# A change to a kernel

A Trainium2 kernel in Tile for eight cores. Each change is traced through the code before it is run; then its result is given, and at the end why.

## The inputs

From the reference program:

~~~python
D_MODEL = 1024
BATCH = 1
SEQ = 256
DEPTH = 2
CHUNK = 64
N_MIXERS = 2
LRU_WIDTH = D_MODEL
LRU_BLOCKS = 8
LRU_BLOCK = LRU_WIDTH // LRU_BLOCKS
CONV_WIDTH = 4
LRU_C = 8.0
FOX_HEADS = 16
FOX_HEAD_DIM = D_MODEL // FOX_HEADS
Q_BLOCK = 2 * CHUNK
D_FF = 7 * D_MODEL // 2
N_EXPERTS = 8
TOP_K = 2
RMS_EPS = 1e-6
N_LRU = (DEPTH + 1) // 2
N_FOX = DEPTH // 2
N_DENSE = (DEPTH + 1) // 2
N_MOE = DEPTH // 2
kernel_name = "hybrid_rglru_fox_moe_trunk"
_drawn_inputs = setup_float32
def setup_float32(seed: int = 0) -> dict:
    key = jax.random.key(0)
    ks = jax.random.split(key, 24)
    f32 = jnp.float32
    nrm = lambda k, shape, s: jax.random.normal(k, shape, f32) * s
    D = D_MODEL
    u = jax.random.uniform(ks[8], (N_LRU, LRU_WIDTH), f32, minval=0.9, maxval=0.999)
    a0 = u ** (1.0 / LRU_C)
    log_lambda = jnp.log(a0) - jnp.log1p(-a0)
    return {
        "x": nrm(ks[0], (BATCH, SEQ, D), 1.0),
        "norm_mix": 1.0 + nrm(ks[1], (DEPTH, D), 0.01),
        "norm_ffn": 1.0 + nrm(ks[2], (DEPTH, D), 0.01),
        "lru_w_in": nrm(ks[3], (N_LRU, D, 2 * LRU_WIDTH), D ** -0.5),
        "lru_conv_w": nrm(ks[4], (N_LRU, CONV_WIDTH, LRU_WIDTH), CONV_WIDTH ** -0.5),
        "lru_conv_b": nrm(ks[5], (N_LRU, LRU_WIDTH), 0.01),
        "lru_w_a": nrm(ks[6], (N_LRU, LRU_BLOCKS, LRU_BLOCK, LRU_BLOCK), LRU_BLOCK ** -0.5),
        "lru_b_a": nrm(ks[7], (N_LRU, LRU_WIDTH), 0.01),
        "lru_w_x": nrm(ks[9], (N_LRU, LRU_BLOCKS, LRU_BLOCK, LRU_BLOCK), LRU_BLOCK ** -0.5),
        "lru_b_x": nrm(ks[10], (N_LRU, LRU_WIDTH), 0.01),
        "lru_log_lambda": log_lambda,
        "lru_w_out": nrm(ks[11], (N_LRU, LRU_WIDTH, D), LRU_WIDTH ** -0.5),
        "fox_w_in": nrm(ks[12], (N_FOX, D, 4 * D + FOX_HEADS), D ** -0.5),
        "fox_b_f": jax.random.uniform(ks[13], (N_FOX, FOX_HEADS), f32, minval=1.0, maxval=6.0),
        "fox_q_gain": 1.0 + nrm(ks[14], (N_FOX, FOX_HEAD_DIM), 0.01),
        "fox_k_gain": 1.0 + nrm(ks[15], (N_FOX, FOX_HEAD_DIM), 0.01),
        "fox_w_out": nrm(ks[16], (N_FOX, D, D), D ** -0.5),
        "ffn_w_gate": nrm(ks[17], (N_DENSE, D, D_FF), D ** -0.5),
        "ffn_w_up": nrm(ks[18], (N_DENSE, D, D_FF), D ** -0.5),
        "ffn_w_down": nrm(ks[19], (N_DENSE, D_FF, D), D_FF ** -0.5),
        "moe_router": nrm(ks[20], (N_MOE, D, N_EXPERTS), D ** -0.5),
        "moe_w_gate": nrm(ks[21], (N_MOE, N_EXPERTS, D, D_FF), D ** -0.5),
        "moe_w_up": nrm(ks[22], (N_MOE, N_EXPERTS, D, D_FF), D ** -0.5),
        "moe_w_down": nrm(ks[23], (N_MOE, N_EXPERTS, D_FF, D), D_FF ** -0.5),
    }
def setup_float32(seed=0):
    import zlib
    import numpy as np
    out = dict(_drawn_inputs(seed))
    spreads = {}
    factors = {'lru_b_a': 8.0, 'lru_b_x': 4.031, 'fox_q_gain': 4.012, 'fox_k_gain': 4.042}
    for name, (base, spread) in spreads.items():
        noise = np.random.default_rng([zlib.crc32(name.encode()), seed]).standard_normal(out[name].shape)
        drawn = base * np.exp(spread * noise) if base else spread * noise
        out[name] = __import__('jax').numpy.asarray(drawn.astype(out[name].dtype))
    for name, factor in factors.items():
        out[name] = (out[name] * factor).astype(out[name].dtype)
    return out
def setup_inputs():
    return {k: jnp.asarray(v).astype(jnp.bfloat16) for k, v in setup_float32(0).items()}
~~~

## The kernel

This version passes the check below. Parts that the changes do not touch are left out, as marked.

~~~python
from concourse import mybir
from concourse.masks import make_identity
import concourse.bass as bass
import concourse.dve_ops as dve_ops
BF = mybir.dt.bfloat16
F32 = mybir.dt.float32
HF = mybir.dt.float16
ACTF = mybir.ActivationFunctionType
ALU = mybir.AluOpType
AX = mybir.AxisListType
ALLC = ("core_a", "core_b", "hbm")
G = [list(range(8))]
# ... lines 13 to 34 left out
def kernel(tc, ins, outs):
    nc = tc.nc
    S, D, FF, E = 256, 1024, 448, 8
    FT, FP = 4, 112
    bulk_dmas = []
    def bulk(out, in_, depth=4):
        i = nc.sync.dma_start(out=out, in_=in_)
        if len(bulk_dmas) >= depth:
            tc.add_manual_dep(i.ins, bulk_dmas[-depth].ins.name,
                              mybir.DependencyInfo(mybir.DependencyClass.Sync, mybir.DependencyReason.DATA),
                              reason="keep the DMA queue short")
        bulk_dmas.append(i)
# ... lines 47 to 49 left out
    with (
        tc.sbuf_pool(name="const", bufs=1) as cp,
        tc.sbuf_pool(name="moea", bufs=1) as ma,
        tc.psum_pool(name="ps", bufs=8) as pp,
    ):
        fp = early.enter_context(tc.sbuf_pool(name="ffnw", bufs=1))
        wp = early.enter_context(tc.sbuf_pool(name="wts", bufs=1))
        ap0 = early.enter_context(tc.sbuf_pool(name="act", bufs=1))
# ... lines 58 to 61 left out
        NOSYNC = mybir.DependencyInfo(mybir.DependencyClass.NoSync, mybir.DependencyReason.DATA)
        def act(*args, **kw):
            i = nc.scalar.activation(*args, **kw)
            if act_state["pending"] is not None:
                tc.add_manual_dep(i.ins, act_state["pending"].ins.name, NOSYNC, reason="table set")
                act_state["pending"] = None
            act_state["last"] = i
            return i
        def table(name):
            p = nc.scalar.preload_act_table_set(name)
# ... lines 72 to 77 stand in the diff
            @staticmethod
            def tile(shape, dt, name, tag=None):
                n = mybir.dt.size(dt)
                for d in shape[1:]:
                    n *= d
                if n <= 512 or name.endswith("_r") or name == "x0s" or name == "dgc":
                    return ap0.tile(shape, dt, name=name, tag=tag or name)
                if n <= 1056:
                    return p1k.tile(shape, dt, name=name, tag="t1k")
                if n <= 2048:
                    return p2k.tile(shape, dt, name=name, tag="t2k")
                return p4k.tile(shape, dt, name=name, tag="t4k")
        def bank(name, dt=F32, n=512):
            return pp.tile([128, n], dt, name=name, tag="b")
        ident = cp.tile([128, 128], BF, name="ident")
        make_identity(nc, ident[:])
        xt = ap.tile([128, 2, D], BF, name="xt")
        for n in range(2):
            nc.sync.dma_start(out=xt[:, n], in_=ins["x"][0][n * 128 : n * 128 + 128, :])
        pid = nc.sync.partition_id()
        prm = ap0.tile([40, 128], BF, name="prm")
        prm0 = ap0.tile([16, 128], BF, name="prm0")
        nc.vector.memset(prm[:], 0.0)
        prm2 = ap0.tile([4, 128], BF, name="prm2")
        nc.scalar.dma_start(out=prm0[:], in_=ins["norm_mix"][:, :].rearrange("l (k p) -> (l k) p", p=128))
        nc.scalar.dma_start(out=prm[32:36, :], in_=ins["lru_conv_w"][0])
        for r, nm in ((36, "lru_conv_b"), (37, "lru_b_a"), (38, "lru_b_x"), (39, "lru_log_lambda")):
            nc.gpsimd.dma_start(out=prm[r : r + 1, :], in_=ins[nm][:, :])
        nc.gpsimd.dma_start(out=prm[16:18, :], in_=ins["norm_ffn"][:, :])
        w_in = wp.tile([128, 8, 2, 128], BF, name="w_in")
        for j in (1, 0):
            nc.sync.dma_start(
                out=w_in[:, :, j, :],
                in_=ins["lru_w_in"][0][:, bass.ds(pid * 128 + j * D, 128)].rearrange("(k p) c -> p k c", p=128))
        w_a = wp.tile([128, 2, 128], BF, name="w_a")
        nc.sync.dma_start(out=w_a[:, 0, :], in_=ins["lru_w_a"][0, 0])
        nc.sync.dma_start(out=w_a[:, 1, :], in_=ins["lru_w_x"][0, 0])
        wo1 = wp.tile([128, 8, 128], BF, name="wo1")
        for hk in range(2):
            bulk(wo1[:, hk * 4 : hk * 4 + 4], ins["lru_w_out"][0].rearrange("(k p) c -> p k c", p=128)[:, hk * 4 : hk * 4 + 4])
        xs = ap.tile([128, 2, 128], BF, name="xs")
        nc.sync.dma_start(out=xs[:], in_=ins["x"][0][:, bass.ds(pid * 128, 128)].rearrange("(n p) d -> p n d", p=128))
        wfg = fp.tile([128, 8, FF], BF, name="wfg")
        wfu = fp.tile([128, 8, FF], BF, name="wfu")
        for w, nm in ((wfg, "ffn_w_gate"), (wfu, "ffn_w_up")):
            for hk in range(4):
                bulk(w[:, hk * 2 : hk * 2 + 2, :],
                     ins[nm][0].rearrange("(k p) f -> p k f", p=128)[:, hk * 2 : hk * 2 + 2, :])
        wfd = fp.tile([FP, FT, D], BF, name="wfd")
        for hk in range(4):
            bulk(wfd[:, hk, :], ins["ffn_w_down"][0][hk * FP : hk * FP + FP, :])
        nc.sync.dma_start(out=prm2[0:1, :], in_=ins["norm_mix"][1:2, bass.ds(pid * 128, 128)])
        for r, nm in ((1, "fox_q_gain"), (2, "fox_k_gain")):
            for h in range(2):
                nc.gpsimd.dma_start(out=prm2[r : r + 1, h * 64 : h * 64 + 64], in_=ins[nm][:, :])
# ... lines 133 to 165 left out
        one128 = cp.tile([128, 128], BF, name="one128")
        nc.vector.memset(one128[:], 1.0)
        ustr = cp.tile([128, 128], BF, name="ustr")
# ... lines 169 to 171 left out
        iot = cp.tile([128, 512], HF, name="iot")
        nc.gpsimd.iota(iot[:], pattern=[[1, 512]], base=0, channel_multiplier=0, allow_small_or_imprecise_dtypes=True)
        ones1 = ap0.tile([128, 1], F32, name="ones1")
        nc.vector.memset(ones1[:], 1.0)
        identf = ap0.tile([128, 128], F32, name="identf")
        nc.vector.tensor_copy(identf[:], ident[:])
        epst = cp.tile([128, 1], F32, name="epst")
        nc.vector.memset(epst[:], EPS)
        tiny = ap0.tile([128, 1], F32, name="tiny")
        nc.vector.memset(tiny[:], 1e-30)
        WB = 2 * 7168 + 8192
        def load_expert(pool, e, off):
            wg = pool.tile([128, 8, FF], BF, name="wg%d" % e, offset=off)
            wu = pool.tile([128, 8, FF], BF, name="wu%d" % e, offset=off + 7168)
            wd = pool.tile([128, FT, D], BF, name="wd%d" % e, offset=off + 14336)
            nc.gpsimd.memset(wd[0:64, 3, :], 0.0)
            for w, nm in ((wg, "moe_w_gate"), (wu, "moe_w_up")):
                for hk in range(4):
                    bulk(w[:, hk * 2 : hk * 2 + 2, :],
                         ins[nm][0, e].rearrange("(k p) f -> p k f", p=128)[:, hk * 2 : hk * 2 + 2, :])
            src = ins["moe_w_down"][0, e]
            for hk in range(3):
                bulk(wd[:, hk, :], src[hk * 128 : hk * 128 + 128, :])
            bulk(wd[64:128, 3, :], src[384:448, :])
            return wg, wu, wd
        experts = [load_expert(ma, e, e * WB) for e in range(4)]
        def allgather(name, mine, small=None):
            every = ap.tile([128, 8, S], mine.dtype, name=name)
            shared = [every[:]]
            if small is not None:
                sev = ap.tile([128, 8, 2], F32, name=name + "_ss")
                shared.append(sev[:])
            with tc.collective(replica_groups=G, shared_outs=shared, sems=len(shared)) as cc:
                inc = cc.remote_dma_broadcast_einops(every[:], mine, remote_sem=cc.sems[0], repeat="R p f -> S p R f")
                if small is not None:
                    inc2 = cc.remote_dma_broadcast_einops(sev[:], small, remote_sem=cc.sems[1], repeat="R p f -> S p R f")
                cc.wait_inc(cc.sems[0], inc, acquire=[every[:]])
                if small is not None:
                    cc.wait_inc(cc.sems[1], inc2, acquire=[sev[:]])
            if small is None:
                return every
            return every, sev
        def local_ss(xr, name):
            sq = ap.tile([128, S], F32, name=name + "_sq")
            act(sq[:], xr, ACTF.Square)
            ps = bank(name + "_lss")
            for n in range(2):
                nc.tensor.matmul(ps[:, n : n + 1], lhsT=sq[:, n * 128 : n * 128 + 128], rhs=ones1[:], start=True, stop=True)
# ... lines 220 to 232 stand in the diff
            for n in range(2):
                nc.tensor.matmul(ps[:, n * 128 : n * 128 + 128], lhsT=rb[:, n], rhs=identf[:], start=True, stop=True)
            rs = ap.tile([128, S], F32, name=name + "_rs")
            nc.scalar.copy(rs[:], ps[:, 0:S])
            return rs
        def total(sev, name):
            ss = ap.tile([128, 2], F32, name=name + "_sst")
            nc.vector.tensor_reduce(ss[:], sev[:].rearrange("p r n -> p n r"), AX.X, ALU.add)
            return ss[:]
        def finish(name, ps, resid, residg, g):
            xg = ap.tile([128, S], HF, name=name + "_g")
# ... lines 244 to 250 stand in the diff
            nc.gpsimd.tensor_scalar(o[:], x[:], g, None, ALU.mult)
            return o
        def warm(b, n, src):
            for _ in range(n):
                nc.tensor.matmul(b[:, 0 : src.shape[-1]], lhsT=one128[:], rhs=src, start=True, stop=True)
        ss0 = ap.tile([128, 2], F32, name="ss0")
# ... lines 257 to 267 stand in the diff
            for kk in range(4):
                k = hk * 4 + kk
                for n in range(2):
                    nc.tensor.transpose(tp[:, kk * S + n * 128 : kk * S + n * 128 + 128], xt[:, n, k * 128 : k * 128 + 128], ident[:])
# ... lines 272 to 278 stand in the diff
        nc.vector.tensor_copy(pv[:], pps[:, 0:40])
        g_ffn0, g_ffn1 = pv[:, 16:17], pv[:, 17:18]
        dgc = ap.tile([128, 4, 128], BF, name="dgc")
        for j in range(4):
# ... lines 283 to 287 left out
        act(sp[:, 3:4], sp[:, 2:3], ACTF.Exp)
        act(sp[:, 4:5], sp[:, 3:4], ACTF.Ln, bias=1.0)
        table("exp_and_others")
        nc.vector.tensor_tensor(sp[:, 5:6], sp[:, 1:2], sp[:, 4:5], ALU.add)
        nsp4, psp4 = sp[:, 6:7], sp[:, 7:8]
        nc.vector.tensor_scalar(nsp4, sp[:, 5:6], -4.0, None, ALU.mult)
        nc.vector.tensor_scalar(psp4, sp[:, 5:6], 4.0, None, ALU.mult)
# ... lines 295 to 312 stand in the diff
        for j in range(2):
            nc.tensor.matmul(gp[:, j * S : j * S + S], lhsT=w_a[:, j, :], rhs=xcb[:], start=True, stop=True)
        y2 = ap.tile([128, S], F32, name="y2")
        nc.vector.tensor_tensor(y2[:], yy[:], yy[:], ALU.mult)
        nc.vector.tensor_scalar(y2[:], y2[:], 0.044715, 1.0, ALU.mult, ALU.add)
        nc.vector.tensor_tensor(y2[:], y2[:], yy[:], ALU.mult)
        th = ap.tile([128, 2, S], F32, name="th")
        for j in range(2):
            act(th[:, j], gp[:, j * S : j * S + S], ACTF.Tanh, bias=hb[:, j : j + 1], scale=0.5)
        tl = ap.tile([128, S], F32, name="tl")
        act(tl[:], th[:, 0], ACTF.Tanh, bias=psp4, scale=psp4)
        aa = ap.tile([128, S], F32, name="aa")
        act(aa[:], th[:, 0], ACTF.Exp, bias=nsp4, scale=nsp4)
        gy = ap.tile([128, S], F32, name="gy")
        act(gy[:], y2[:], ACTF.Tanh, scale=0.7978845608028654)
        table(LNEXP)
        gx = ap.tile([128, S], F32, name="gx")
        nc.vector.scalar_tensor_tensor(gx[:], th[:, 1], 1.0, xcb[:], ALU.add, ALU.mult)
        lv = ap.tile([128, S], F32, name="lv")
        nc.vector.tensor_tensor(lv[:], aa[:], aa[:], ALU.mult)
        nc.vector.scalar_tensor_tensor(lv[:], lv[:], 1.0, tl[:], ALU.add, ALU.mult)
        l1 = ap.tile([128, S], F32, name="l1")
        act(l1[:], lv[:], ACTF.Ln, bias=tiny[:])
        ml = ap.tile([128, S], F32, name="ml")
        act(ml[:], l1[:], ACTF.Exp, scale=0.5)
# ... lines 338 to 343 stand in the diff
        nc.vector.tensor_tensor(g1[:], hs[:], gy[:], ALU.mult)
        tps = bank("tps", BF, 1024)
        for n in range(2):
            nc.tensor.transpose(tps[:, n * 128 : n * 128 + 128], xs[:, n, :], ident[:])
        x0s = ap.tile([128, S], F32, name="x0s")
        nc.scalar.copy(x0s[:], tps[:, 0:S])
        x0g = scaled(x0s, g_ffn0, "x0g")
        pps = bank("pps", BF, 1024)
        nc.tensor.transpose(pps[:, 0:3], prm2[0:3], ident[0:3, 0:3])
        pv2 = ap.tile([128, 4], F32, name="pv2")
        nc.scalar.copy(pv2[:, 0:3], pps[:, 0:3])
        g_mix1 = pv2[:, 0:1]
        qg = ap.tile([128, 1], F32, name="qg")
        nc.gpsimd.tensor_scalar(qg[:], pv2[:, 1:2], 0.125, None, ALU.mult)
# ... lines 358 to 364 stand in the diff
        x1b, x1q, x1s = out_proj("x1", wo1, g1a, x0s, x0g, g_ffn0, g1[:])
# ... lines 366 to 372 stand in the diff
                for jj in range(2):
                    j = hj * 2 + jj
# ... lines 375 to 381 stand in the diff
        rs1b = rs1[0:FP].unsqueeze(1).broadcast_to([FP, 2, S])
        for hj in range(2):
            z = ap.tile([FP, 2, S], F32, name="z", tag="z%d" % hj)
            nc.vector.tensor_tensor(z[:], gps[hj][0:FP].rearrange("p (j t) -> p j t", j=2), rs1b, ALU.mult)
            sg = ap.tile([FP, 2, S], F32, name="sg", tag="sg%d" % hj)
            act(sg[:], z[:], ACTF.Silu)
            nc.vector.tensor_tensor(sg[:], sg[:], rs1b, ALU.mult)
            nc.vector.tensor_tensor(af[:, hj * 2 : hj * 2 + 2], ups[hj][0:FP].rearrange("p (j t) -> p j t", j=2), sg[:], ALU.mult)
        def rs_partials(name, banks, resid, residg, g):
            snd = ap.tile([128, 8, S], HF, name=name + "_snd")
            for i, b in enumerate(banks):
                dst = snd[:, 2 * i : 2 * i + 2].rearrange("p a t -> p (a t)")
                if i % 2 == 0:
                    nc.vector.tensor_copy(dst, b[:])
                else:
                    nc.scalar.copy(dst, b[:])
            rcv = ap.tile([128, 8, S], HF, name=name + "_rcv")
            with tc.collective(replica_groups=G, shared_outs=[rcv[:]], sems=1) as cc:
                (r,) = cc.sems
# ... lines 401 to 407 stand in the diff
        dbanks = [bank("fd") for _ in range(4)]
        for hj in range(2):
            for i, b in enumerate(dbanks):
                for a in range(2):
                    dt = 2 * i + a
                    for j in (2 * hj, 2 * hj + 1):
                        nc.tensor.matmul(b[:, a * S : a * S + S], lhsT=wfd[:, j, dt * 128 : dt * 128 + 128], rhs=af[:, j],
                                         start=(j == 0 and a == 0), stop=(j == FT - 1 and a == 1), skip_group_check=True)
        table(LNEXP)
        x2b, x2q, x2s = rs_partials("x2", dbanks, x1s, x1g, g_mix1)
        x2a, x2e = allgather("x2a", x2b[:], x2q[:])
        wrf = ap0.tile([128, E], F32, name="wrf")
        nc.gpsimd.tensor_scalar(wrf[:], wr[:], g_ffn1, None, ALU.mult)
        qz = ap.tile([128, 2, S], HF, name="qz", tag="qz")
        nc.gpsimd.memset(qz[:], 0.0)
# ... lines 423 to 429 stand in the diff
                                 start=(k == 0), stop=(k == 7))
        kp, qp = bank("kp"), bank("qp")
        for b, j in ((kp, 1), (qp, 0)):
            for k in range(8):
# ... lines 434 to 436 left out
        nc.vector.tensor_scalar(ev[:], ss2, EPS / D, EPS * EPS, ALU.mult, ALU.add)
        evb = ap.tile([128, 2, 128], BF, name="evb")
        nc.vector.tensor_copy(evb[:], ev[:].unsqueeze(2).broadcast_to([128, 2, 128]))
        rt, rb2 = rstd(ss2, "n2")
        fz = ap.tile([128, 2, 2], F32, name="fz")
        for n in range(2):
            nc.vector.scalar_tensor_tensor(fz[:, n], fgp[:, n * 2 : n * 2 + 2], rt[:, n : n + 1], bf2[:], ALU.mult, ALU.add)
# ... lines 444 to 447 left out
        act(fe[:], fa[:], ACTF.Exp)
        fl = ap.tile([128, 4], F32, name="fl")
        act(fl[:], fe[:], ACTF.Ln, bias=1.0)
# ... lines 451 to 457 left out
        nc.gpsimd.tensor_copy(lfb[:, 1], llo[:].unsqueeze(2).broadcast_to([128, 4, 128]))
        nc.vector.tensor_copy(lfb[:, 0], lhi[:].unsqueeze(2).broadcast_to([128, 4, 128]))
        nrm = {}
        for nm, b in (("k", kp), ("q", qp)):
            sq_ = ap.tile([128, S], F32, name=nm + "sq")
            act(sq_[:], b[:, 0:S], ACTF.Square)
            ssb = bank(nm + "ss")
# ... lines 465 to 469 left out
        for nm in ("k", "q"):
            ln_ = ap.tile([128, S], F32, name=nm + "ln")
            act(ln_[:], nrm[nm][:, 0:S], ACTF.Ln)
            rr[nm] = ap.tile([128, S], F32, name=nm + "rr")
            act(rr[nm][:], ln_[:], ACTF.Exp, scale=-0.5)
        table("exp_and_others")
        scb = [bank("sc%d" % qb) for qb in range(2)]
        for qb in range(2):
            for h in range(2):
                nk = (qb + 1) * 128
                o = scb[qb][:, h * S : h * S + nk]
                for n in range(qb + 1):
                    for hl in range(2):
                        nc.tensor.matmul(o[:, n * 128 : nk], lhsT=lfb[:, hl, n * 2 + h, :], rhs=ucum[:, n, n * 128 : nk],
                                         start=(h == 0 and n == 0 and hl == 0), stop=False, skip_group_check=True)
                nc.tensor.matmul(o[:, qb * 128 : nk], lhsT=ident[:], rhs=cmask[:], start=False, stop=False, skip_group_check=True)
        kn = ap.tile([128, S], HF, name="kn")
        nc.vector.scalar_tensor_tensor(kn[:], kp[:, 0:S], pv2[:, 2:3], rr["k"][:], ALU.mult, ALU.mult)
# ... lines 488 to 498 stand in the diff
                nc.tensor.matmul(vf[:, n * 128 : n * 128 + 128], lhsT=x2a[:, k, n * 128 : n * 128 + 128], rhs=wvf[:, k, 0:128],
                                 start=(k == 0), stop=(k == 7))
        rs2 = spread(rb2, "n2")
# ... lines 502 to 507 stand in the diff
        dg = ap.tile([128, 2, 2, 128], HF, name="dg")
        for qb in range(2):
            nk = (qb + 1) * 128
            scv = scb[qb][:].rearrange("p (h k) -> p h k", h=2)[:, :, 0:nk]
# ... lines 512 to 528 stand in the diff
        ptp = [bank("ptp0"), bank("ptp1")]
        slots = [(0, 0, 0), (0, 1, 0), (1, 0, 0), (1, 0, 1), (1, 1, 0), (1, 1, 1)]
        for i, (qb, h, kb) in enumerate(slots):
            b = ptp[0] if i < 2 else ptp[1]
            ii = i if i < 2 else i - 2
# ... lines 534 to 540 stand in the diff
            for c, (i, (_, h, kb)) in enumerate(mm):
                nc.tensor.matmul(oT[:, qb * 128 : qb * 128 + 128], lhsT=vz[:, kb, h, :], rhs=pT[:, i], start=(c == 0), stop=(c == len(mm) - 1))
        og = ap.tile([128, S], HF, name="og")
        nc.vector.scalar_tensor_tensor(og[:], gth[:], 1.0, oT[:, 0:S], ALU.add, ALU.mult)
# ... lines 545 to 594 stand in the diff
        nc.vector.tensor_tensor(M12[:].rearrange("p n s e -> p (n s) e"), iot[:, 0:8].unsqueeze(1).broadcast_to([128, 4, 8]),
                                i8f[:].rearrange("p n s -> p (n s)").unsqueeze(2).broadcast_to([128, 4, 8]), ALU.is_equal)
        M = cp.tile([128, 2, 8], BF, name="M")
        nc.vector.tensor_tensor(M[:], M12[:, :, 0], M12[:, :, 1], ALU.add)
        rps = mbk[5]
# ... lines 600 to 604 left out
        rk = cp.tile([128, 3, 8], F32, name="rk")
        nc.vector.tensor_copy(rk[:].rearrange("p a b -> p (a b)"), rps[:, 0:24])
        no = cp.tile([128, 2, 8], F32, name="no")
        nc.vector.tensor_scalar(no[:, 0], rk[:, 2], 1.0, None, ALU.max)
# ... lines 609 to 638 stand in the diff
        early.close()
        with tc.sbuf_pool(name="moeb", bufs=1, reuse_waits="tile") as mb:
            experts += [load_expert(mb, e, (e - 4) * WB) for e in range(4, 8)]
            ypk = ma.tile([128, 8, 768], BF, name="ypk", offset=0)
# ... lines 643 to 646 left out
            def onehot(e):
                Pe = cp.tile([128, 2, S], BF, name="Pe", tag="Pe%d" % (e % 2))
                for n in range(2):
                    o, i = Pe[:, n], iot[:, 0:S]
                    if e >= 2:
                        o, i = o.shape_from_register(s1["v"][e]), i.shape_from_register(s1["v"][e])
                    nc.vector.tensor_scalar(o, i, rkp[:, n, e : e + 1], rt3[:, n : n + 1], ALU.is_equal, ALU.mult)
                Pes[e] = Pe
            def gather(e, part):
                if part == 0:
                    hgs[e] = cp.tile([128, 8, S], BF, name="hg", tag="hg%d" % (e % 2))
                hg = hgs[e]
                for i in (2 * part, 2 * part + 1):
                    b = mbk[i % 2]
                    for kk in range(2):
                        k = 2 * i + kk
                        for n in range(2):
                            nc.tensor.matmul(b[:, kk * S : kk * S + S].shape_from_register(s1["t"][e]), lhsT=x3a[:, k, n, :],
                                             rhs=Pes[e][:, n, :].shape_from_register(s1["t"][e]), start=(n == 0), stop=(n == 1))
                    dst = hg[:, 2 * i : 2 * i + 2]
                    if i % 2 == 0:
                        nc.vector.tensor_copy(dst.shape_from_register(s2["v"][e]), two_d(b[:]).shape_from_register(s2["v"][e]))
                    else:
                        act(dst.shape_from_register(s2["s"][e]), two_d(b[:]).shape_from_register(s2["s"][e]), ACTF.Copy)
            FO = (0, 128, 256, 320)
            def gate_up(e, hj):
                wg, wu, _ = experts[e]
                if hj == 0:
                    ams[e] = cp.tile([128, FT, S], BF, name="am", tag="am%d" % (e % 2))
                am = ams[e]
                gpt, upt = mbk[2 + hj * 2], mbk[3 + hj * 2]
                for dst, w in ((gpt, wg), (upt, wu)):
                    for jj in range(2):
                        f0 = FO[hj * 2 + jj]
                        for k in range(8):
                            nc.tensor.matmul(dst[:, jj * S : jj * S + S].shape_from_register(s1["t"][e]), lhsT=w[:, k, f0 : f0 + 128],
                                             rhs=hgs[e][:, k, :].shape_from_register(s1["t"][e]), start=(k == 0), stop=(k == 7))
                sg = cp.tile([128, 2, S], BF, name="msg", tag="msg%d" % hj)
                act(sg[:].shape_from_register(s2["s"][e]), two_d(gpt[:]).shape_from_register(s2["s"][e]), ACTF.Silu)
                for jj in range(2):
                    nc.vector.custom_op(dve_ops.TENSOR_MUL_SAT, out=am[:, hj * 2 + jj].shape_from_register(s1["v"][e]),
                                        in0=upt[:, jj * S : jj * S + S].shape_from_register(s1["v"][e]),
                                        in1=sg[:, jj].shape_from_register(s1["v"][e]), s0=BIG, s1=-BIG)
            offs = {}
            def down(e, part):
                wd = experts[e][2]
# ... lines 693 to 699 stand in the diff
                            nc.tensor.matmul(b[:, a * S : a * S + S].shape_from_register(s1["t"][e]), lhsT=wd[:, j, dt * 128 : dt * 128 + 128],
                                             rhs=ams[e][:, j, :].shape_from_register(s1["t"][e]), start=(j == 0), stop=(j == FT - 1))
                    src = two_d(b[:])
                    if i % 2 == 0:
                        nc.vector.tensor_copy(ypk[:, 2 * i : 2 * i + 2, bass.ds(offs[e][0], S)], src)
                    else:
                        nc.scalar.copy(ypk[:, 2 * i : 2 * i + 2, bass.ds(offs[e][1], S)], src)
            CT = cp.tile([128, 2, 512], BF, name="CT")
            ct2 = cp.tile([128, 512], BF, name="ct2")
            C = cp.tile([128, 4, S], BF, name="C")
            def combine_weights():
                nc.vector.tensor_tensor(dv[:], m8[:, :, 1], m8[:, :, 0], ALU.subtract)
                nc.vector.tensor_tensor(dv[:], dv[:], rt3[:], ALU.mult)
                act(th2[:], dv[:], ACTF.Exp)
                table("silu_and_others")
                t21 = cp.tile([128, 2], F32, name="t21")
                nc.vector.tensor_scalar(t21[:], th2[:], 1.0, None, ALU.add)
                w12 = cp.tile([128, 2, 2], F32, name="w12")
                nc.vector.reciprocal(w12[:, :, 0], t21[:])
                nc.vector.tensor_tensor(w12[:, :, 1], w12[:, :, 0], th2[:], ALU.mult)
                sl = cp.tile([128, 2, 8], F32, name="sl")
                nc.vector.tensor_tensor(sl[:], rk[:, 0:2], no[:, 1:2].broadcast_to([128, 2, 8]), ALU.add)
                slm = cp.tile([128, 2, 2, 8], F32, name="slm")
                nc.vector.tensor_tensor(slm[:], M12[:], sl[:].unsqueeze(2).broadcast_to([128, 2, 2, 8]), ALU.mult)
                s12 = cp.tile([128, 2, 2], F32, name="s12")
                nc.vector.tensor_reduce(s12[:], slm[:], AX.X, ALU.add)
                for n in range(2):
                    nc.gpsimd.tensor_scalar(CT[:, n], iot[:], s12[:, n, 0:1], w12[:, n, 0:1], ALU.is_equal, ALU.mult)
                    nc.gpsimd.tensor_scalar(ct2[:], iot[:], s12[:, n, 1:2], w12[:, n, 1:2], ALU.is_equal, ALU.mult)
                    nc.gpsimd.tensor_tensor(CT[:, n], CT[:, n], ct2[:], ALU.add)
            def combine_matrix():
                for i in range(2):
                    b = mbk[i]
# ... lines 733 to 736 left out
                                             start=True, stop=True)
                    dst = C[:, 2 * i : 2 * i + 2].rearrange("p a b -> p (a b)")
                    if i == 0:
# ... lines 740 to 760 stand in the diff
                if e > 0:
                    down(e - 1, 0)
                if e < 7:
# ... lines 764 to 772 left out
            down(7, 1)
            rcv = ma.tile([128, 8, 512], BF, name="rcv", offset=WB)
            with tc.collective(replica_groups=G, shared_outs=[rcv[:]], sems=1) as cc:
# ... lines 776 to 782 stand in the diff
                                     start=(r == 0), stop=(r == 7))
            tsb = cp.tile([128, 4, 128], BF, name="tsb", tag="msg0")
            nc.vector.tensor_copy(tsb[:, 0:2].rearrange("p a d -> p (a d)"), tsp[:, 0:256])
            nc.scalar.copy(tsb[:, 2:4].rearrange("p a d -> p (a d)"), tsp[:, 256:512])
            for n in range(2):
                for sb in range(4):
                    nc.tensor.matmul(fps[:, n * 128 : n * 128 + 128], lhsT=C[:, sb, n * 128 : n * 128 + 128], rhs=tsb[:, sb, :],
                                     start=(sb == 0), stop=(sb == 3))
            yo = cp.tile([128, 2, 128], BF, name="yo")
            for n in range(2):
                nc.vector.tensor_tensor(yo[:, n], fps[:, n * 128 : n * 128 + 128], x3t[:, n], ALU.add)
            ya = [ma.tile([128, 8, 128], BF, name="ya%d" % n, offset=2 * WB + n * 2048) for n in range(2)]
            with tc.collective(replica_groups=G, shared_outs=[ya[0][:], ya[1][:]], sems=2) as cc:
                incs = [cc.remote_dma_broadcast_einops(ya[n][:], yo[:, n], remote_sem=cc.sems[n], repeat="R p d -> S p R d") for n in range(2)]
                for n in range(2):
                    cc.wait_inc(cc.sems[n], incs[n], acquire=[ya[n][:]])
            nc.sync.dma_start(out=outs[0][0][0:128, :], in_=ya[0][:].rearrange("p r d -> p (r d)"))
            nc.scalar.dma_start(out=outs[0][0][128:256, :], in_=ya[1][:].rearrange("p r d -> p (r d)"))
~~~

## The check

Each version is built for the chip and then run in the instruction-level simulator with its race detector on. The run must end, and the outputs must be finite and agree with the reference within bounds. A version can fail by a data race, a semaphore race, a deadlock, NaN or inf, wrong values, a read of memory that it has not written, or a refusal by the build. The simulator fills memory that was never written with NaN and refuses most reads of bytes that still belong to an earlier tile. Tile gives a tile its slot at its first write; tiles of one tag take their slots in the order in which the code first writes them, while other ready work may be reordered; a deadlock over slots is found when the kernel is built.

## Change 1, to the kernel above

~~~diff
--- before.py
+++ after.py
@@ -72,6 +72,8 @@
             if act_state["last"] is not None:
                 tc.add_manual_dep(p.ins, act_state["last"].ins.name, NOSYNC, reason="table set")
             act_state["pending"] = p
+        def order(first, second):
+            tc.add_manual_dep(second.ins, first.ins.name, NOSYNC, reason="order on one engine")
         LNEXP = "natural_log_exp_and_others"
         table(LNEXP)
         class ap:
@@ -220,13 +222,15 @@
             o = ap.tile([128, 2], F32, name=name + "_lso")
             nc.vector.tensor_copy(o[:], ps[:, 0:2])
             return o
-        def rstd(ss, name):
+        def rstd(ss, name, after=None):
             rt = ap.tile([128, 2], F32, name=name + "_rt")
             ln = ap.tile([128, 2], F32, name=name + "_lnt")
             act(ln[:], ss, ACTF.Ln, bias=epst[:], scale=1.0 / D)
             act(rt[:], ln[:], ACTF.Exp, scale=-0.5)
             rb = ap.tile([128, 2, 128], F32, name=name + "_rb")
-            nc.vector.tensor_copy(rb[:], rt[:].unsqueeze(2).broadcast_to([128, 2, 128]))
+            i = nc.vector.tensor_copy(rb[:], rt[:].unsqueeze(2).broadcast_to([128, 2, 128]))
+            if after is not None:
+                order(after, i)
             return rt, rb
         def spread(rb, name):
             ps = bank(name + "_rsp")
@@ -244,7 +248,7 @@
             nc.vector.scalar_tensor_tensor(xg[:], ps, g, residg[:], ALU.mult, ALU.add)
             xr = ap.tile([128, S], F32, name=name + "_r")
             nc.vector.tensor_tensor(xr[:], ps, resid[:], ALU.add)
-            warm(bank(name + "_wm"), 5, xg[:])
+            warm(bank(name + "_wm"), 6, xg[:])
             return xg, local_ss(xr[:], name), xr
         def scaled(x, g, name):
             o = ap.tile([128, S], F32, name=name + "_r")
@@ -257,11 +261,10 @@
         for n in range(2):
             junk = p2k.tile([128, D], BF, name="junk", tag="t2k")
             act(junk[:], xt[:, n], ACTF.Square, accum_out=ss0[:, n : n + 1])
-        rt0, rb0 = rstd(ss0[:], "n0")
         pps = bank("pps", BF, 1024)
         nc.tensor.transpose(pps[:, 0:16], prm0[:], ident[0:16, 0:16])
         gm = ap.tile([128, 16], F32, name="gm")
-        nc.vector.tensor_copy(gm[:], pps[:, 0:16])
+        gm_i = nc.vector.tensor_copy(gm[:], pps[:, 0:16])
         xT = ap.tile([128, 8, S], HF, name="xT")
         for hk in range(2):
             tp = bank("tp", BF, 1024)
@@ -272,7 +275,10 @@
             src = tp[:].rearrange("p (k t) -> p k t", k=4)
             for kk in range(4):
                 k = hk * 4 + kk
-                nc.vector.tensor_scalar(xT[:, k], src[:, kk], gm[:, k : k + 1], None, ALU.mult)
+                xT_i = nc.vector.tensor_scalar(xT[:, k], src[:, kk], gm[:, k : k + 1], None, ALU.mult)
+                if k == 4:
+                    x4_i = xT_i
+        rt0, rb0 = rstd(ss0[:], "n0", after=x4_i)
         pps = bank("pps", BF, 1024)
         nc.tensor.transpose(pps[:, 0:40], prm[:], ident[0:40, 0:40])
         pv = cp.tile([128, 40], F32, name="pv")
@@ -295,18 +301,18 @@
         hb = ap.tile([128, 2], F32, name="hb")
         nc.vector.tensor_scalar(hb[:], pv[:, 37:39], 0.5, None, ALU.mult)
         rs0 = spread(rb0, "n0")
-        yx = bank("yx")
+        yx = [bank("yb"), bank("xb")]
         for j in (1, 0):
             for k in range(8):
-                nc.tensor.matmul(yx[:, j * S : j * S + S], lhsT=w_in[:, k, j, :], rhs=xT[:, k], start=(k == 0), stop=(k == 7))
+                nc.tensor.matmul(yx[j][:, 0:S], lhsT=w_in[:, k, j, :], rhs=xT[:, k], start=(k == 0), stop=(k == 7))
         xpad = ap.tile([128, S + 4], HF, name="xpad", tag="xpad")
         nc.vector.memset(xpad[:, 0:4], 0.0)
-        nc.vector.tensor_tensor(xpad[:, 4:], yx[:, S:], rs0[:], ALU.mult)
+        nc.vector.tensor_tensor(xpad[:, 4:], yx[1][:, 0:S], rs0[:], ALU.mult)
         xcp = bank("xcp")
         for j in range(4):
             nc.tensor.matmul(xcp[:, 0:S], lhsT=dgc[:, j], rhs=xpad[:, 1 + j : 1 + j + S], start=(j == 0), stop=(j == 3))
         yy = ap.tile([128, S], F32, name="yy")
-        nc.vector.tensor_tensor(yy[:], yx[:, 0:S], rs0[:], ALU.mult)
+        nc.vector.tensor_tensor(yy[:], yx[0][:, 0:S], rs0[:], ALU.mult)
         xcb = ap.tile([128, S], HF, name="xcb")
         act(xcb[:], xcp[:, 0:S], ACTF.Identity, bias=pv[:, 36:37])
         gp = bank("gp")
@@ -338,6 +344,9 @@
         nc.vector.scalar_tensor_tensor(gy[:], gy[:], 1.0, yy[:], ALU.add, ALU.mult)
         bb = ap.tile([128, S], F32, name="bb")
         nc.vector.scalar_tensor_tensor(bb[:], ml[:], 0.25, gx[:], ALU.mult, ALU.mult)
+        wb = bank("wb")
+        for _ in range(2):
+            nc.tensor.matmul(wb[:, 0:S], lhsT=identf[:], rhs=bb[:], start=True, stop=True)
         hs = ap.tile([128, S], F32, name="hs")
         nc.vector.tensor_tensor_scan(hs[:], aa[:], bb[:], 0.0, ALU.mult, ALU.add)
         g1 = ap.tile([128, S], HF, name="g1")
@@ -358,7 +367,7 @@
         g1a = allgather("g1a", g1[:])
         def out_proj(name, w, acts, resid, residg, g, src):
             ps = bank(name + "_ps")
-            warm(ps, 12, src)
+            warm(ps, 14, src)
             for k in range(8):
                 nc.tensor.matmul(ps[:, 0:S], lhsT=w[:, k, :], rhs=acts[:, k], start=(k == 0), stop=(k == 7))
             return finish(name, ps[:, 0:S], resid, residg, g)
@@ -366,7 +375,7 @@
         x1a, x1e = allgather("x1a", x1b[:], x1q[:])
         x1g = scaled(x1s, g_mix1, "x1mg")
         gps, ups = [bank("fg") for _ in range(2)], [bank("fu") for _ in range(2)]
-        warm(gps[0], 6, x1b[:])
+        warm(gps[0], 15, x1b[:])
         rt1, rb1 = rstd(total(x1e, "n1"), "n1")
         for hj in range(2):
             for dst, w in ((gps[hj], wfg), (ups[hj], wfu)):
@@ -375,7 +384,7 @@
                     for k in range(8):
                         nc.tensor.matmul(dst[0:FP, jj * S : jj * S + S], lhsT=w[:, k, j * FP : j * FP + FP], rhs=x1a[:, k],
                                          start=(k == 0), stop=(k == 7))
-                if hj == 0 and w is wfg:
+                if hj == 0 and w is wfu:
                     rs1 = spread(rb1, "n1")
                     table("silu_and_others")
         af = ap.tile([FP, FT, S], HF, name="af")
@@ -401,7 +410,7 @@
                 inc = cc.remote_dma_broadcast_einops(rcv[:], snd[:], remote_sem=r, rearrange="R p S f -> S p R f")
                 cc.wait_inc(r, inc, acquire=[rcv[:]])
             ps = bank(name + "_sum")
-            warm(ps, 10, snd[:, 7])
+            warm(ps, 24, snd[:, 7])
             for k in range(8):
                 nc.tensor.matmul(ps[:, 0:S], lhsT=ident[:], rhs=rcv[:, k], start=(k == 0), stop=(k == 7))
             return finish(name, ps[:, 0:S], resid, residg, g)
@@ -423,7 +432,7 @@
         vz = ap.tile([128, 2, 2, 128], HF, name="vz", tag="vz")
         nc.gpsimd.memset(vz[:], 0.0)
         fgp = bank("fgp")
-        warm(fgp, 6, x2b[:])
+        warm(fgp, 10, x2b[:])
         for n in range(2):
             for k in range(8):
                 nc.tensor.matmul(fgp[:, n * 2 : n * 2 + 2], lhsT=x2a[:, k, n * 128 : n * 128 + 128], rhs=wvf[:, k, 128:130],
@@ -488,11 +497,6 @@
         for h in range(2):
             r = slice(h * 64, h * 64 + 64)
             nc.vector.scalar_tensor_tensor(qz[r, h], qp[r, 0:S], qg[r], rr["q"][r], ALU.mult, ALU.mult)
-        for qb in range(2):
-            for h in range(2):
-                nk = (qb + 1) * 128
-                nc.tensor.matmul(scb[qb][:, h * S : h * S + nk], lhsT=qz[:, h, qb * 128 : qb * 128 + 128], rhs=kn[:, 0:nk],
-                                 start=False, stop=(h == 1), skip_group_check=True)
         vf = bank("vf")
         for n in range(2):
             for k in range(8):
@@ -502,6 +506,17 @@
         gT = bank("gT")
         for k in range(8):
             nc.tensor.matmul(gT[:, 0:S], lhsT=wqkg[:, k, 2, :], rhs=x2a[:, k], start=(k == 0), stop=(k == 7))
+        for qb in range(2):
+            for h in range(2):
+                nk = (qb + 1) * 128
+                nc.tensor.matmul(scb[qb][:, h * S : h * S + nk], lhsT=qz[:, h, qb * 128 : qb * 128 + 128], rhs=kn[:, 0:nk],
+                                 start=False, stop=(h == 1), skip_group_check=True)
+        for n in range(2):
+            for h in range(2):
+                nc.vector.tensor_scalar(vz[:, n, h, h * 64 : h * 64 + 64], vf[:, n * 128 + h * 64 : n * 128 + h * 64 + 64],
+                                        rt[:, n : n + 1], 0.5, ALU.mult, ALU.mult)
+        gs = ap.tile([128, S], F32, name="gs")
+        nc.vector.tensor_tensor(gs[:], gT[:, 0:S], rs2[:], ALU.mult)
         pr = ap.tile([128, 2, 2, S], HF, name="pr")
         mx = ap.tile([128, 2, 2], F32, name="mx")
         sm = ap.tile([128, 2, 2], F32, name="sm")
@@ -512,17 +527,11 @@
             nc.vector.tensor_reduce(mx[:, qb], scv, AX.X, ALU.max, negate=True)
             for h in range(2):
                 act(pr[:, qb, h, 0:nk], scv[:, h], ACTF.Exp, bias=mx[:, qb, h : h + 1], accum_out=sm[:, qb, h : h + 1])
-        for n in range(2):
-            for h in range(2):
-                nc.vector.tensor_scalar(vz[:, n, h, h * 64 : h * 64 + 64], vf[:, n * 128 + h * 64 : n * 128 + h * 64 + 64],
-                                        rt[:, n : n + 1], 0.5, ALU.mult, ALU.mult)
         for qb in range(2):
             rsm = ap.tile([128, 2], F32, name="rsm", tag="rsm%d" % qb)
             nc.vector.reciprocal(rsm[:], sm[:, qb])
             for h in range(2):
                 nc.vector.tensor_scalar(dg[:, qb, h], ident[:], rsm[:, h : h + 1], None, ALU.mult)
-        gs = ap.tile([128, S], F32, name="gs")
-        nc.vector.tensor_tensor(gs[:], gT[:, 0:S], rs2[:], ALU.mult)
         gth = ap.tile([128, S], F32, name="gth")
         act(gth[:], gs[:], ACTF.Tanh, scale=0.5)
         pT = ap.tile([128, 6, 128], HF, name="pT")
@@ -534,7 +543,7 @@
             nc.tensor.matmul(b[:, ii * 128 : ii * 128 + 128], lhsT=pr[:, qb, h, kb * 128 : kb * 128 + 128], rhs=dg[:, qb, h], start=True, stop=True)
         nc.vector.tensor_copy(pT[:, 0:2].rearrange("p a b -> p (a b)"), ptp[0][:, 0:256])
         nc.vector.tensor_copy(pT[:, 2:4].rearrange("p a b -> p (a b)"), ptp[1][:, 0:256])
-        nc.scalar.copy(pT[:, 4:6].rearrange("p a b -> p (a b)"), ptp[1][:, 256:512])
+        act(pT[:, 4:6].rearrange("p a b -> p (a b)"), ptp[1][:, 256:512], ACTF.Copy)
         oT = bank("oT")
         for qb in range(2):
             mm = [(i, s) for i, s in enumerate(slots) if s[0] == qb]
@@ -545,50 +554,51 @@
         table(LNEXP)
         oga = allgather("oga", og[:])
         psT = bank("psT")
-        warm(psT, 12, og[:])
+        warm(psT, 18, og[:])
         for k in range(8):
             nc.tensor.matmul(psT[:, 0:S], lhsT=wo2[:, k, :], rhs=oga[:, k], start=(k == 0), stop=(k == 7))
         x3T = ap.tile([128, S], F32, name="x3T")
         nc.vector.tensor_tensor(x3T[:], psT[:, 0:S], x2s[:], ALU.add)
         sq3 = ap.tile([128, S], F32, name="sq3")
         act(sq3[:], x3T[:], ACTF.Square)
-        lps, pst = bank("lps"), bank("pst")
+        lps, pst, sps = bank("lps"), bank("pst"), bank("sps")
         for n in range(2):
             t = slice(n * 128, n * 128 + 128)
-            nc.tensor.matmul(lps[:, n * 16 : n * 16 + 8], lhsT=x3T[:, t], rhs=wrf[:], start=True, stop=True)
+            nc.tensor.matmul(lps[:, n * 8 : n * 8 + 8], lhsT=x3T[:, t], rhs=wrf[:], start=True, stop=True)
+        for n in range(2):
+            nc.tensor.transpose(pst[:, n * 128 : n * 128 + 128], x3T[:, n * 128 : n * 128 + 128], identf[:])
         for n in range(2):
             t = slice(n * 128, n * 128 + 128)
-            nc.tensor.matmul(lps[:, n * 16 + 8 : n * 16 + 9], lhsT=sq3[:, t], rhs=ones1[:], start=True, stop=True)
-        lsm = ap0.tile([128, 2, 9], F32, name="lsm")
-        nc.vector.tensor_copy(lsm[:], lps[:, 0:32].rearrange("p (n c) -> p n c", n=2)[:, :, 0:9])
-        for n in range(2):
-            nc.tensor.transpose(pst[:, n * 128 : n * 128 + 128], x3T[:, n * 128 : n * 128 + 128], identf[:])
+            nc.tensor.matmul(sps[:, n : n + 1], lhsT=sq3[:, t], rhs=ones1[:], start=True, stop=True)
+        lsm = ap0.tile([128, 2, 8], F32, name="lsm")
+        nc.vector.tensor_copy(lsm[:].rearrange("p n e -> p (n e)"), lps[:, 0:16])
         pstv = pst[:, 0:S].rearrange("p (n d) -> p n d", n=2)
         x3g = ap0.tile([128, 2, 128], BF, name="x3g")
         nc.vector.tensor_tensor(x3g[:], pstv, gbc[:].unsqueeze(1).broadcast_to([128, 2, 128]), ALU.mult)
+        ssm = ap0.tile([128, 2], F32, name="ssm")
+        nc.vector.tensor_copy(ssm[:], sps[:, 0:2])
         x3t = cp.tile([128, 2, 128], F32, name="x3t")
         nc.scalar.copy(x3t[:], pstv)
         x3a = cp.tile([128, 8, 2, 128], BF, name="x3a")
-        l3a = cp.tile([128, 8, 2, 9], F32, name="l3a")
-        with tc.collective(replica_groups=G, shared_outs=[l3a[:], x3a[:]], sems=2) as cc:
+        l3a = cp.tile([128, 8, 2, 8], F32, name="l3a")
+        s3a = cp.tile([128, 8, 2], F32, name="s3a")
+        with tc.collective(replica_groups=G, shared_outs=[l3a[:], s3a[:], x3a[:]], sems=3) as cc:
             inc = cc.remote_dma_broadcast_einops(l3a[:], lsm[:], remote_sem=cc.sems[0], repeat="R p n c -> S p R n c")
-            inc2 = cc.remote_dma_broadcast_einops(x3a[:], x3g[:], remote_sem=cc.sems[1], repeat="R p n d -> S p R n d")
+            inc2 = cc.remote_dma_broadcast_einops(s3a[:], ssm[:], remote_sem=cc.sems[1], repeat="R p n -> S p R n")
+            inc3 = cc.remote_dma_broadcast_einops(x3a[:], x3g[:], remote_sem=cc.sems[2], repeat="R p n d -> S p R n d")
             cc.wait_inc(cc.sems[0], inc, acquire=[l3a[:]])
-            cc.wait_inc(cc.sems[1], inc2, acquire=[x3a[:]])
+            cc.wait_inc(cc.sems[1], inc2, acquire=[s3a[:]])
+            cc.wait_inc(cc.sems[2], inc3, acquire=[x3a[:]])
         mbk = [bank("mb%d" % i) for i in range(8)]
         for i in (6, 7):
             nc.tensor.matmul(mbk[i][:], lhsT=ident[:], rhs=iot[:], start=True, stop=True)
-        lgs = cp.tile([128, 2, 9], F32, name="lgs")
+        lgs = cp.tile([128, 2, 8], F32, name="lgs")
         nc.vector.tensor_reduce(lgs[:], l3a[:].rearrange("p r n c -> p n c r"), AX.X, ALU.add)
         m8 = cp.tile([128, 2, 8], F32, name="m8")
         i8 = cp.tile([128, 2, 8], mybir.dt.uint32, name="i8")
         for n in range(2):
             nc.vector.max(m8[:, n], lgs[:, n, 0:8])
             nc.vector.max_index(i8[:, n], m8[:, n], lgs[:, n, 0:8])
-        lnt3 = cp.tile([128, 2], F32, name="lnt3")
-        act(lnt3[:], lgs[:, :, 8], ACTF.Ln, bias=epst[:], scale=1.0 / D)
-        rt3 = cp.tile([128, 2], F32, name="rt3")
-        act(rt3[:], lnt3[:], ACTF.Exp, scale=-0.5)
         i8f = cp.tile([128, 2, 2], F32, name="i8f")
         nc.vector.tensor_copy(i8f[:], i8[:, :, 0:2])
         M12 = cp.tile([128, 2, 2, 8], F32, name="M12")
@@ -609,30 +619,42 @@
         incl = cp.tile([128, 8], F32, name="incl")
         nc.vector.tensor_tensor_scan(incl[:], one128[:, 0:8], rk[:, 2], 0.0, ALU.mult, ALU.add)
         nc.vector.tensor_tensor(no[:, 1], incl[:], rk[:, 2], ALU.subtract)
-        noi = cp.tile([1, 16], mybir.dt.int32, name="noi")
-        nc.vector.tensor_copy(noi[:], no[0:1].rearrange("p a b -> p (a b)"))
+        noi = cp.tile([1, 20], mybir.dt.int32, name="noi")
+        for c, v in ((16, 1), (17, S), (18, 2)):
+            nc.gpsimd.memset(noi[:, c : c + 1], v)
+        nc.vector.tensor_copy(noi[:, 0:16], no[0:1].rearrange("p a b -> p (a b)"))
         rkp = cp.tile([128, 2, 8], F32, name="rkp")
         nc.vector.scalar_tensor_tensor(rkp[:], rk[:, 0:2], 1000.0, M[:], ALU.add, ALU.mult)
         nc.vector.tensor_scalar(rkp[:], rkp[:], -1000.0, None, ALU.add)
+        ss3 = cp.tile([128, 2], F32, name="ss3")
+        nc.vector.tensor_reduce(ss3[:], s3a[:].rearrange("p r n -> p n r"), AX.X, ALU.add)
+        lnt3 = cp.tile([128, 2], F32, name="lnt3")
+        act(lnt3[:], ss3[:], ACTF.Ln, bias=epst[:], scale=1.0 / D)
+        rt3 = cp.tile([128, 2], F32, name="rt3")
+        act(rt3[:], lnt3[:], ACTF.Exp, scale=-0.5)
         dv = cp.tile([128, 2], F32, name="dv")
         th2 = cp.tile([128, 2], F32, name="th2")
         engs = {"t": nc.tensor, "v": nc.vector, "s": nc.scalar}
         raw = {}
         def load_regs(key):
             eng = engs[key]
-            n = 8 if key == "t" else 16
-            raw[key] = [eng.alloc_register("r%s%d" % (key, i)) for i in range(n)]
-            eng.load(raw[key], noi[0:1, 0:n])
+            raw[key] = [eng.alloc_register("r%s%d" % (key, i)) for i in range(19)]
+            eng.load(raw[key], noi[0:1, 0:19])
         s1, s2 = {"t": {}, "v": {}}, {"v": {}, "s": {}}
-        def set_shapes(key, e):
-            eng = engs[key]
-            v = eng.snap(raw[key][e], min_val=1, max_val=256)
+        def set_shapes(key, quad):
+            eng, rg = engs[key], raw[key]
+            one, half, pair = rg[16], rg[17], rg[18]
+            es = range(quad * 4, quad * 4 + 4)
+            out = []
+            if key != "t":
+                for e in es:
+                    s2[key][e] = eng.shape_register(8 + e)
+                out.append(eng.move_shape([s2[key][e] for e in es], [[(one, rg[e]), (half, pair), (one, one), (one, one)] for e in es]))
             if key != "s":
-                s1[key][e] = eng.shape_register(e)
-                eng.move_shape([s1[key][e]], [[(1, v)]])
-            if key != "t":
-                s2[key][e] = eng.shape_register(8 + e)
-                eng.move_shape([s2[key][e]], [[(1, v), (S, 2)]])
+                for e in es:
+                    s1[key][e] = eng.shape_register(e)
+                out.append(eng.move_shape([s1[key][e] for e in es], [[(one, rg[e]), (one, one), (one, one), (one, one)] for e in es]))
+            return out
         def offset(key, e):
             return engs[key].snap(raw[key][8 + e], min_val=0, max_val=512)
         load_regs("t")
@@ -693,7 +715,7 @@
                 if part == 0:
                     offs[e] = (offset("v", e), offset("s", e))
                 for i in (2 * part, 2 * part + 1):
-                    b = mbk[6 + i % 2]
+                    b = mbk[6 + i % 2] if e < 7 or i < 2 else mbk[i]
                     for a in range(2):
                         dt = 2 * i + a
                         for j in range(FT):
@@ -740,21 +762,17 @@
                         nc.vector.tensor_copy(dst, b[:])
                     else:
                         nc.scalar.copy(dst, b[:])
-            def shapes(e):
-                for key in ("t", "v", "s"):
-                    set_shapes(key, e)
             onehot(0)
             load_regs("v")
             load_regs("s")
-            shapes(0)
+            for quad in range(2):
+                for key in ("t", "v", "s"):
+                    set_shapes(key, quad)
             gather(0, 0)
             gather(0, 1)
             onehot(1)
-            shapes(1)
             combine_weights()
             for e in range(8):
-                if e < 6:
-                    shapes(e + 2)
                 if e < 7:
                     gather(e + 1, 0)
                 gate_up(e, 0)
@@ -776,7 +794,7 @@
                 inc = cc.remote_dma_broadcast_einops(rcv[:], ypk[:, :, 0:512], remote_sem=cc.sems[0], rearrange="R p S f -> S p R f")
                 cc.wait_inc(cc.sems[0], inc, acquire=[rcv[:]])
             tsp, fps = mbk[0], mbk[1]
-            warm(fps, 8, ypk[:, 7, 0:S])
+            warm(fps, 32, ypk[:, 7, 0:S])
             for sb in range(4):
                 for r in range(8):
                     nc.tensor.matmul(tsp[:, sb * 128 : sb * 128 + 128], lhsT=rcv[:, r, sb * 128 : sb * 128 + 128], rhs=ident[:],
~~~

### Trace

1. Hunks in order.
 - 72: helper `order`, a NoSync edge.
 - 220, 257, 272: `rstd` gains `after`; the n0 call moves below the `xT` loop (tile `n0_rb`).
 - 244, 358, 366, 401, 423, 545, 776: longer `warm` counts.
 - 295: `yx` becomes banks `yb`, `xb`.
 - 338: bank `wb`, two fp32 matmuls on `bb`.
 - 375: `rs1` and the Silu table load move one weight later.
 - 488, 502, 512: score matmuls go after `gT`; `vz` scaling and `gs` go before the softmax.
 - 534: `nc.scalar.copy` becomes `act(... Copy)`.
 - 545: bank `sps`; `lsm`, `l3a`, `lgs` shrink to 8 columns; new `ssm`, `s3a`, third semaphore.
 - 609: `noi` grows to 20; `rt3` moves; shape registers are set in quads.
 - 693: `down(7, 1)` uses `mbk[2]` and `mbk[3]`.
 - 740: all shapes are set up front.

2. `order(after, i)`: is there a cycle? `x4_i` is the vector `tensor_scalar` at k = 4, bound before `rstd` is called. It reads `tp` and `gm`, and neither comes from `rb0`. The edge points from an earlier instruction to a later one on VectorE. `n0_rb` is still written before `spread(rb0, "n0")`. No cycle.

3. `yx` split: j = 1 writes `xb`, j = 0 writes `yb`, each columns 0:256 over 8 matmuls. The reads are `yx[1][:, 0:S]` for `xpad` and `yx[0][:, 0:S]` for `yy`. Every reader was renamed to match its writer.

4. `wb`: lhsT is `identf` (F32, 128x128) and rhs is `bb` (F32, 128x256), giving 256 fp32 columns, half a bank. `identf` is written by `tensor_copy` far above and `bb` by the line just before. Nobody reads `wb`. Its slot needs an older bank released, and those older banks are read by work that does not wait on `wb`. Closed.

5. Longer `warm` runs: each is `start=True, stop=True` into a bank whose real group begins with start at k = 0 and rewrites what is read. `gps[0]` is warmed on columns 0:256; the later group writes partitions 0:112 in columns 0:512, and readers take `[0:FP]`. `fps` is warmed on 0:256 and later written there. Closed.

6. Attention reorder: `scb[qb]` still gets its first `start` from the decay matmuls, then the score matmuls, then the `tensor_reduce` to `mx`. `vf` and `gT` are separate banks, so no `first_mm` reaches the score banks. `vz` reads `vf` and `rt`, `gs` reads `gT` and `rs2`, and all four are written above the new place. First writes of banks keep the order sc0, sc1, vf, n2_rsp, gT, ptp0. At most about seven of the eight stay live (sc0, sc1, vf, gT, ptp0, ptp1, oT). The order of `gs` and `dg` in tag `t1k` changes; the depth of that pool is in left-out lines, but `gs` needs neither `dg` nor the softmax.

7. `act(... ACTF.Copy)`: the Trainium skill's ScalarE page says copy is filler in every table set, so the active Tanh/Exp set serves it. The new edge only places the next `table(LNEXP)` after it. Closed.

8. Router split: `lps` columns 0:8 and 8:16 are written and `lsm` copies 0:16. `sps` columns 0 and 1 are written and `ssm` copies 0:2. Each group is one matmul, and a later `first_mm` clears bits but not data, so values survive. The collective has `sems=3`, with increments inc, inc2, inc3 each waited on its own semaphore and each destination acquired. `lgs[:, :, 8]` has no printed reader left; `ss3` replaces it. `rt3` is built before `onehot` and `combine_weights` and while LNEXP is current.

9. Registers: is `noi` written wherever it is loaded? Columns 0:16 come from `no`; 16, 17, 18 from memsets with 1, 256, 2. The load reads 0:19, and column 19 is never read. For e = 5, s2 becomes `(1, count), (256, 2), (1, 1), (1, 1)`, the old `(1, v), (S, 2)` padded. `offset` still uses `raw[key][8 + e]`, the second row of `no`. Both quads run before `gather(0, 0)`, so every key 0..7 exists. Whether `move_shape` takes raw registers four at a time is not shown, and the Trainium skill does not say; nothing printed contradicts it.

10. Bank choice in `down`: `b = mbk[6 + i % 2] if e < 7 or i < 2 else mbk[i]`. Trips: e = 0, i = 0 gives 6; e = 4, i = 3 gives 7; e = 7, part 0 gives 6 and 7; e = 7, part 1 gives i = 2 -> `mbk[2]`, i = 3 -> `mbk[3]`. Is there a hazard with `gate_up(7, 0)`, which uses `gpt, upt = mbk[2], mbk[3]`? Its readers, the Silu and `TENSOR_MUL_SAT`, read these same tiles, so Tile orders the new matmuls after them. No race.

11. Is every column that `down` reads written under these tiles? The matmul output is `b[:, a * S : a * S + S].shape_from_register(s1["t"][e])`, count 7 columns in each half. The evacuation is unshaped: `src = two_d(b[:])`, then `nc.vector.tensor_copy(ypk[:, 2 * i : 2 * i + 2, bass.ds(offs[e][0], S)], src)`. It reads all 512 columns.

12. For banks 6 and 7 this closes through `for i in (6, 7): nc.tensor.matmul(mbk[i][:], lhsT=ident[:], rhs=iot[:], ...)`, which fills 512 columns once. That loop was not extended to 2 and 3.

13. Who else writes `mbk[2]` and `mbk[3]`? `gate_up(e, 0)` writes `dst[:, jj * S : jj * S + S].shape_from_register(s1["t"][e])`, again only count e columns per half. `gather` uses `mbk[0]` and `mbk[1]`, `combine_matrix` uses `mbk[0]` and `mbk[1]`, `rps` is `mbk[5]`. So each half is covered only up to the largest expert count. With 256 tokens and two choices the counts sum to 512, about 64 per expert. Full coverage would need one expert chosen by all 256 tokens, which random router weights do not give. If the largest count were 90, columns 90:256 and 346:512 would be unwritten.

14. Could the left-out lines fill them? Lines 643-646 stand where `hgs`, `ams`, `Pes` and `two_d` must be defined, and 600-604 feed `rps`. No printed reader before this change needed banks 2 and 3 whole. The stray values would be numerically harmless: expert 7 ends at column 512 of `ypk`, and only 0:512 is sent. The read itself is still made. The slots behind `mbk[2]` and `mbk[3]` served many earlier tiles of tag `b`, so the unwritten columns still belong to those tiles, and the simulator refuses that read.

15. After it: the ending's `tsp` and `fps` use `mbk[0]` and `mbk[1]`, with their written columns covering their reads. Nothing further.

16. Ranking: the read in steps 11 to 14 occurs on every schedule, at `down(7, 1)`, i = 2 on VectorE or i = 3 on ScalarE. Less certain is the register form in step 9, a possible build refusal without printed evidence. The forecast is a refused read of PSUM columns that the tiles `mbk[2]` and `mbk[3]` never wrote.

Verdict before the run: it reads memory that it has not written, or goes out of bounds (chance of passing: 6 in 100).

### Result

The version read memory that it had not written, or went out of bounds.

~~~text
concourse.bass_interp.WorkerFailure: Worker process crashed during simulation: 1 (exit code 1), 2 (exit code 1), 3 (exit code 1), 4 (exit code 1), 5 (exit code 1), 6 (exit code 1), 7 (exit code 1), 8 (exit code 1)
Worker 1 raised RuntimeError: Attempt to read data for psum tensor mb2_981 (id: 47) accessed memory that's potentially conflicting with
- tp_309 (line 93, id: 3)
- fg_491 (line 93, id: 17)
- vf_832 (line 93, 
~~~

## Trying a fix

Steps 10 to 13 found this fault: `mb2_981` (id 47) is the `mbk[2]` that `down(7, 1)` evacuates whole. `tp_309`, `fg_491` and `vf_832` are earlier owners of its slot; the list is cut there. Banks 2 and 3 need the full-width fill that banks 6 and 7 receive.

~~~diff
--- before.py
+++ after.py
@@ -591,5 +591,5 @@
             cc.wait_inc(cc.sems[2], inc3, acquire=[x3a[:]])
         mbk = [bank("mb%d" % i) for i in range(8)]
-        for i in (6, 7):
+        for i in (6, 7, 2, 3):
             nc.tensor.matmul(mbk[i][:], lhsT=ident[:], rhs=iot[:], start=True, stop=True)
         lgs = cp.tile([128, 2, 8], F32, name="lgs")
~~~

The fill writes all 512 columns of `mbk[2]` and `mbk[3]` with finite numbers before `gate_up`, and later start flags clear bits, not data. Their slots are now taken earlier, but the previous readers, of `psT`, `lps`, `pst` and `sps` among others, wait on no fill. Eight banks still suffice. The register form in step 9 passed the build; values after expert 7 remain a smaller risk. Chance of passing: 88 in 100.

The patched version passed the check.

The run confirms that the full-width fill of `mbk[2]` and `mbk[3]` removes the refused read, and that eight banks still suffice; the patched version was not run on a chip. The patch gives the two tiles a write of every column that the evacuation reads and keeps every hunk of the change, at the price of two more matmuls and two slots taken earlier. It satisfies the check but does not change the output: the columns that only the fill defines are expert 7's surplus, which lands at or beyond column 512 of `ypk` and is not sent. Another place to mend is the evacuation in `down`, which could be shaped to what is written.

## Why change 1 failed

The check's rule decides it: the simulator refuses most reads of bytes that still belong to an earlier tile, the evacuations in `down` among them, and matmuls cut short by a shape register do not cover an unshaped evacuation. Before the change `down` used only `mbk[6]` and `mbk[7]`, filled by `for i in (6, 7)`. On a chip, the code suggests little harm: expert 7's surplus lands at or beyond column 512 of `ypk`, and only `ypk[:, :, 0:512]` is sent. No chip run shows this.

The trace in hindsight. Steps 10 to 14 decided it, step 12 naming the unextended prefill loop. Two steps are wrong in part. Step 5 says that each `warm` goes into a bank whose real group begins with start at k = 0; the `warm` in `finish`, one of the changed counts, goes into its own bank `name + "_wm"`, which has no real group and which nothing reads, and the group in `fps` starts at sb = 0. Its conclusion that the longer runs are harmless stands. Step 6 says "At most about seven of the eight stay live (sc0, sc1, vf, gT, ptp0, ptp1, oT)": those seven cannot all be live together, because `ptp1` needs `dg`, `dg` needs `sm`, and `sm` comes from the Exp activations that are the last readers of the score banks, so `sc0` and `sc1` are done before `ptp1` is first written. The list also leaves out `kp`, `qp` and `n2_rsp`, which can be live beside `sc0`, `sc1` and `vf`, so it does not establish the bound. The harmless conclusion stands: the build found no deadlock over slots.

Step 13's "about 64 per expert" is 512 / 8 and holds as a mean; its case of 90 is an illustration. Step 14 asked what the left-out lines might write; the message settles that nothing filled `mb2` whole. The doubt of step 9 about `move_shape` is settled by the pass of the patched version, which keeps those lines.

To carry over. When an evacuation that reads a whole bank is moved to another bank while its matmuls are cut short by a shape register, check that the writes made under the new tile together cover every column that the evacuation reads, or shape the evacuation to what is written.
